# A change to a kernel

A Trainium2 kernel in raw Bass. Each change is traced through the code before it is run; then its result is given, and at the end why.

## The inputs

From the reference program:

~~~python
D_MODEL = 2048
BATCH = 1
SEQ = 256
DEPTH = 1
ATTN_HEADS = 16
ATTN_HEAD_DIM = 128
ATTN_W = ATTN_HEADS * ATTN_HEAD_DIM
SSM_HEADS = 32
SSM_HEAD_DIM = 64
SSM_W = SSM_HEADS * SSM_HEAD_DIM
MIX_W = ATTN_W + SSM_W
SSM_GROUPS = 8
SSM_HEADS_PER_GROUP = SSM_HEADS // SSM_GROUPS
SSM_STATE = 128
CONV_WIDTH = 5
CONV_DIM = SSM_W + 2 * SSM_GROUPS * SSM_STATE
CHUNK = 128
IN_W = 3 * ATTN_W + SSM_W + CONV_DIM + 2 * SSM_HEADS
DILATED_PATTERNS = ((128, 1), (512, 4), (2048, 16))
BLK = 64
NUM_BUCKETS = 32
MAX_DISTANCE = 1024
NEG_INF = -1e30
D_FF = 4 * D_MODEL
EPS = 1e-6
kernel_name = "hybrid_dilated_attn_ssd_block"
_drawn_inputs = setup_inputs
def setup_inputs(seed: int = 0) -> dict:
    key = jax.random.key(seed)
    ks = jax.random.split(key, 20)
    f32 = jnp.float32
    nrm = lambda k, shape, s: jax.random.normal(k, shape, f32) * s
    dt0 = jnp.exp(jax.random.uniform(ks[8], (DEPTH, 2, SSM_HEADS), f32,
                                     math.log(1e-3), math.log(1e-1)))
    return {
        "x": nrm(ks[0], (BATCH, SEQ, D_MODEL), 1.0),
        "norm_mix_g": 1.0 + nrm(ks[1], (DEPTH, D_MODEL), 0.02),
        "w_in": nrm(ks[2], (DEPTH, D_MODEL, IN_W), D_MODEL ** -0.5),
        "q_norm_g": 1.0 + nrm(ks[3], (DEPTH, ATTN_HEAD_DIM), 0.02),
        "k_norm_g": 1.0 + nrm(ks[4], (DEPTH, ATTN_HEAD_DIM), 0.02),
        "rel_bias": nrm(ks[5], (NUM_BUCKETS, ATTN_HEADS), 0.5),
        "conv_w": nrm(ks[6], (DEPTH, CONV_WIDTH, CONV_DIM), CONV_WIDTH ** -0.5),
        "conv_b": nrm(ks[7], (DEPTH, CONV_DIM), 0.01),
        "dt_bias": dt0 + jnp.log(-jnp.expm1(-dt0)),
        "a_log": jnp.log(jax.random.uniform(ks[9], (DEPTH, 2, SSM_HEADS), f32, 1.0, 16.0)),
        "d_skip": 1.0 + nrm(ks[10], (DEPTH, SSM_HEADS), 0.1),
        "ssd_norm_g": 1.0 + nrm(ks[11], (DEPTH, SSM_W), 0.02),
        "w_out": nrm(ks[12], (DEPTH, MIX_W, D_MODEL), MIX_W ** -0.5),
        "norm_mlp_g": 1.0 + nrm(ks[13], (DEPTH, D_MODEL), 0.02),
        "w_up": nrm(ks[14], (DEPTH, D_MODEL, D_FF), D_MODEL ** -0.5),
        "w_down": nrm(ks[15], (DEPTH, D_FF, D_MODEL), D_FF ** -0.5),
    }
def setup_inputs(seed=0):
    import zlib
    import numpy as np
    out = dict(_drawn_inputs(seed))
    spreads = {}
    factors = {'norm_mix_g': 2.921,
     'q_norm_g': 8.0,
     'k_norm_g': 8.0,
     'conv_b': 5.512,
     'ssd_norm_g': 4.533,
     'norm_mlp_g': 3.404}
    for name, (base, spread) in spreads.items():
        noise = np.random.default_rng([zlib.crc32(name.encode()), seed]).standard_normal(out[name].shape)
        drawn = base * np.exp(spread * noise) if base else spread * noise
        out[name] = __import__('jax').numpy.asarray(drawn.astype(out[name].dtype))
    for name, factor in factors.items():
        out[name] = (out[name] * factor).astype(out[name].dtype)
    return out
~~~

## The kernel

This version passes the check below. Parts that the changes do not touch are left out, as marked.

~~~python
import math
from contextlib import ExitStack
import numpy as np
import concourse.bass as bass
from concourse import mybir
P = 128
SEQ, D_MODEL = 256, 2048
HEADS, HEAD_DIM = 16, 128
SSM_HEADS, GROUPS = 32, 8
PER_GROUP = SSM_HEADS // GROUPS
BUCKETS = 32
EPS = 1e-6
PATTERNS = ((128, 1), (512, 4), (2048, 16))
TT = SEQ // P
# ... lines 15 to 18 left out
X_SPLIT = 1280
WIN = 3 * CH
# ... lines 21 to 28 stand in the diff
    nb = BUCKETS // 2
    max_exact = nb // 2
# ... lines 31 to 42 left out
def build(nc, x, norm_mix_g, w_in, q_norm_g, k_norm_g, rel_bias, conv_w, conv_b, dt_bias, a_log,
# ... lines 44 to 46 left out
    ds = bass.ds
# ... lines 48 to 56 left out
    decay_rows = nc.dram_tensor("decay_rows", [64, SEQ], f32).ap()
    with ctx:
# ... lines 59 to 61 left out
        top = [end - 4 * words]
        def place(name, shape, dt=f32, at=None):
            size = 4 * int(np.prod(shape[1:]))
            offset = top[0] if at is None else at
            if at is None:
                top[0] += (size + 31) // 32 * 32
                assert top[0] <= end, (name, top[0], end)
            return nc.alloc_sbuf_tensor_at(name, shape, dt, offset=offset)
# ... lines 70 to 73 left out
        cat_base = top[0]
# ... lines 75 to 78 left out
        raw_at = [top[0] + 4 * KC * UNIT * j for j in range(CH)]
        raw = [place(f"raw{j}", [P, KC, UNIT]) for j in range(CH)]
# ... lines 81 to 88 stand in the diff
        small = place("small", [P, 48])
        halfneg = place("halfneg", [P, 8])
# ... lines 91 to 96 stand in the diff
        rowsA = place("rowsA", [P, P], at=cat_base + 24576)
        rowsB = place("rowsB", [114, P], at=cat_base + 25088)
# ... lines 99 to 103 left out
        rs_diag = place("rs_diag", [P, TT, P], at=phase + 25600)
        xg = [place(f"xg{i}", [P, KC, SEQ], at=phase + 2048 * i) for i in range(2)]
        def at_of(cursor, size):
            offset = cursor[0]
            cursor[0] += size
            return offset
        lo1 = [cat_base + 32768]
        dt_raw = place("dt_raw", [P, KT, 64], at=at_of(lo1, 4096))
        dt_hi = place("dt_hi", [P, KT, 64], f32r, at=at_of(lo1, 4096))
        dt_lo = place("dt_lo", [P, KT, 64], f32r, at=at_of(lo1, 4096))
        lo2 = [cat_base + 32768]
        lo3 = [cat_base]
# ... lines 116 to 131 stand in the diff
        zs = place("zs", [P, 4, SEQ], at=at_of(hi1, 4096))
        conv_in = place("conv_in", [P, 2, 4, SEQ + 4], at=at_of(hi1, 8320))
        assert hi1[0] <= end, (hi1[0], end)
        conv = place("conv", [P, 4, SEQ], at=at_of(lo3, 4096))
        conv_t = place("conv_t", [P, 4, SEQ], at=at_of(lo3, 4096))
        xbc = place("xbc", [P, 4, SEQ], at=at_of(lo3, 4096))
# ... lines 138 to 163 left out
        psum = ctx.enter_context(nc.psum_tensor("psum", [P, 8, UNIT], f32))
        M0, M1 = psum[:, 6, :], psum[:, 7, :]
        def bank_pair(n):
            return psum[:, 2 * n:2 * n + 2, :]
        def tiles(n):
            return bank_pair(n).rearrange("p b (t s) -> p (b t) s", t=2)
        def sem(name):
            return ctx.enter_context(nc.semaphore(name))
        raw_in = [sem(f"raw_in{j}") for j in range(CH)]
        hi_ready, lo_dve, chunk_used = sem("hi_ready"), sem("lo_dve"), sem("chunk_used")
        x_in_s = [sem(f"x_in{t}") for t in range(TT)]
        table_in, ones_rounded, sq_high, sq_low = (sem(n) for n in ("table_in", "ones_rounded", "sq_high", "sq_low"))
        rows_in, relw_in, col_in, dtw_in, dskip_in = (sem(n) for n in (
            "rows_in", "relw_in", "col_in", "dtw_in", "dskip_in"))
        consts, pool_masks = sem("consts"), sem("pool_masks")
        x_sq, x_sq_dve, x_ms, x_rs, rs_diagonal, rs_spread, rs_row_in = (sem(n) for n in (
            "x_sq", "x_sq_dve", "x_ms", "x_rs", "rs_diagonal", "rs_spread", "rs_row_in"))
        params_t, params_ready, rel_done, rel_copied, rel_stored = (sem(n) for n in (
            "params_t", "params_ready", "rel_done", "rel_copied", "rel_stored"))
        xt_done, xg_ready, xh_ready, xl_ready = (sem(n) for n in ("xt_done", "xg_ready", "xh_ready", "xl_ready"))
# ... lines 184 to 198 stand in the diff
        bias_in = [sem(f"bias_in{i}") for i in range(2)]
        qk_transposed, qkT_ready, scores, logits, neg_max, probs, recip, p_normed = (sem(n) for n in (
            "qk_transposed", "qkT_ready", "scores", "logits", "neg_max", "probs", "recip", "p_normed"))
        qkT_high, pT_high = sem("qkT_high"), sem("pT_high")
        p_transposed, pT_ready, pv_done, att_hi, att_lo = (sem(n) for n in (
            "p_transposed", "pT_ready", "pv_done", "att_hi", "att_lo"))
        xres_in, added, squared_mid, mid_step = sem("xres_in"), sem("added"), sem("squared_mid"), sem("mid_step")
        relu_done, relu_squared, hid_hi_s, hid_lo_s, down_added, out_stored = (sem(n) for n in (
            "relu_done", "relu_squared", "hid_hi_s", "hid_lo_s", "down_added", "out_stored"))
        block = ctx.enter_context(nc.Block())
        def positive(count):
            return not isinstance(count, int) or count > 0
# ... lines 211 to 216 left out
        def _(sp):
# ... lines 218 to 228 left out
            def ssd_window(w, m):
                for s in range(WIN):
                    r, j = divmod(s, CH)
                    if r < 2:
# ... lines 233 to 235 left out
                        if m is None and s == 5:
                            sp.dma_start(dt_raw[:, :, :], w_in_v[:, :, COL_DT:COL_DT + 64]).then_inc(dtw_in, 16)
                            sp.dma_start(dtcol[:, 0:1], dt_bias[0].rearrange("d (h o) -> (d h) o", o=1)).then_inc(col_in, 16)
                            sp.dma_start(dtcol[:, 1:2], a_log[0].rearrange("d (h o) -> (d h) o", o=1)).then_inc(col_in, 16)
                            sp.dma_start(dskip_all[:, :], d_skip[0:1, :].broadcast_to([P, SSM_HEADS])).then_inc(dskip_in, 16)
# ... lines 241 to 243 left out
            def load_decay(g):
                src = decay_rows.rearrange("(d h) s -> d h s", d=2)[:, ds(PER_GROUP * g, PER_GROUP), :]
# ... lines 246 to 260 stand in the diff
                    sp.wait_ge(logits, 4 * g + h + 1)
                    sp.dma_start(bias_t[h % 2][:, :].rearrange("p (o j) -> p o j", o=1),
                                 rel_tiles[:, ds(4 * g + h, 1), :]).then_inc(bias_in[h % 2], 16)
            def att_window(a, m, g):
                for s in range(WIN):
                    r, j = divmod(s, CH)
                    load(12 + 3 * a + r, j, [in_cols(j, (COL_Q, COL_K, COL_V)[r] + UNIT * a)])
                    if m is not None:
                        decay_loads(s, None, m)
                    if g is not None:
                        load_bias(s, g)
# ... lines 272 to 314 left out
        def _(pool):
            pool.memset(ident[:, :], 1.0).then_inc(consts, 1)
            pool.memset(ones[:, :], 1.0).then_inc(consts, 1)
            pool.memset(halfneg[:, :], -0.5).then_inc(consts, 1)
            pool.memset(relw[:, :], 1.0).then_inc(consts, 1)
            pool.memset(one_row[:, :], 1.0).then_inc(consts, 1)
            pool.memset(prefix[:, :, 0:1], 0.0).then_inc(consts, 1)
            pool.memset(conv_in[:, :, :, 0:2], 0.0).then_inc(consts, 1)
            pool.memset(conv_in[:, :, :, SEQ + 2:SEQ + 4], 0.0).then_inc(consts, 1)
            pool.memset(dtcol[:, 3:4], 1.0).then_inc(consts, 1)
            pool.memset(mask[:, :, :], 1.0).then_inc(consts, 1)
            pool.wait_ge(consts, 10)
            pool.memset(dtcol[0:32, 3:4], -1.0).then_inc(consts, 1)
# ... lines 328 to 355 stand in the diff
            act.dma_start(relw[0:BUCKETS, :], rel_bias).then_inc(relw_in, 16)
            act.wait_ge(table_in, 1)
            act.wait_ge(x_in_s[0], 16)
            act.activation(squares_act[:, :], x_in[:, 0, :], ACT.Square, accum_out=small[:, 0:1]).then_inc(x_sq, 1)
            act.wait_ge(x_in_s[1], 16)
            act.wait_ge(x_sq, 1)
            act.activation(squares_act[:, X_SPLIT:], x_in[:, 1, X_SPLIT:], ACT.Square, accum_out=small[:, 44:45]).then_inc(x_sq, 1)
            def x_high(R):
                r = R % 8
                act.wait_ge(xg_ready, R + 1)
                act.activation(actT_hi[:, KC * r:KC * r + KC, :], xg[R % 2][:, :, :], ACT.Copy).then_inc(xh_ready, 1)
            def high(U, j):
                act.wait_ge(raw_in[j], 48 * (U + 1))
                act.activation(w_hi[j][:, :, :], raw[j][:, :, :], ACT.Copy).then_inc(hi_ready, 1)
            def high_ahead(U0, s):
                n, j = divmod(s + LEAD, CH)
                high(U0 + n, j)
# ... lines 373 to 419 stand in the diff
                    act.wait_ge(qk_ss, n)
                act.activation(sq_tmp[:, :, :], bank_pair(i), ACT.Square).then_inc(qk_sq, 1)
            def v_copy(a):
                act.wait_ge(chunk_used, WIN * (5 + a))
                act.wait_ge(att_lo, 4 * a + 1)
                act.activation(v_hi[:, :, :], bank_pair(2), ACT.Copy).then_inc(v_high, 1)
            def att_slot(s, g):
                for h in range(4):
                    H = 4 * g + h
# ... lines 429 to 433 left out
                    if s == 6 + 4 * h:
                        act.wait_ge(neg_max, H + 1)
                        for t in range(TT):
                            ins = act.activation(prob[h % 2][:, t, :], prob[h % 2][:, t, :], ACT.Exp,
                                                 bias=soft[:, h % 2, 1, t:t + 1], accum_out=soft[:, h % 2, 2, t:t + 1])
# ... lines 439 to 461 left out
            for s in range(CH - LEAD, WIN):
# ... lines 463 to 466 left out
                if s == 7:
                    act.wait_ge(dt_step, 2)
                    act.activation(dtv["e"][:, :], dtv["e"][:, :], ACT.Exp, scale=-1.0).then_inc(dt_act, 1)
                if s == 8:
                    act.wait_ge(rel_stored, 16)
# ... lines 472 to 504 stand in the diff
                        if s == 2:
                            v_copy(g)
                        att_slot(s, g)
                    if s == 10:
                        qk_square(2 * a, 0, a)
                    if s == 18:
                        qk_square(2 * a + 1, 1, a)
# ... lines 512 to 561 left out
        def _(dve):
            tt_, ts_, stt_ = dve.tensor_tensor, dve.tensor_scalar, dve.scalar_tensor_tensor
# ... lines 564 to 567 left out
            dve.tensor_tensor_reduce(out=squares_dve[:, 0:X_SPLIT], in0=x_in[:, 1, 0:X_SPLIT], in1=x_in[:, 1, 0:X_SPLIT],
                                     scale=1.0, scalar=0.0, op0=ALU.mult, op1=ALU.add,
# ... lines 570 to 603 left out
            def x_low(R):
                r = R % 8
                dve.wait_ge(xh_ready, R + 1)
                tt_(actT_lo[:, KC * r:KC * r + KC, :], xg[R % 2][:, :, :],
                    actT_hi[:, KC * r:KC * r + KC, :].bitcast(f32), ALU.subtract).then_inc(xl_ready, 1)
            def low(U, j):
                dve.wait_ge(hi_ready, CH * U + j + 1)
                tt_(w_lo[j][:, :, :], raw[j][:, :, :], w_hi[j][:, :, :].bitcast(f32), ALU.subtract).then_inc(lo_dve, 1)
# ... lines 612 to 660 stand in the diff
                    ins = stt_(gate_t[:, c, :], xbc[:, c, :], dskip[:, ds(2 * G + c, 1)],
                               M0[:, SEQ * c:SEQ * (c + 1)], ALU.mult, ALU.add)
                ins.then_inc(m0_free, 1)
                dve.wait_ge(m0_free, G + 2)
                dve.wait_ge(z_ready, m + 1)
# ... lines 666 to 681 stand in the diff
                dve.wait_ge(normed, G + 1)
                dve.wait_ge(ssd_hi, G + 1)
                for c in range(2):
                    k = ds(KT + 2 * G + c, 1)
                    ins = stt_(cat_lo[:, k, :], gate_n[:, c:c + 1, :], parB[:, ds(96 + 2 * G + c, 1)],
                               cat_hi[:, k, :].bitcast(f32), ALU.mult, ALU.subtract)
                ins.then_inc(ssd_lo, 1)
# ... lines 689 to 723 stand in the diff
                sq = sq_tmp[:, :, :].rearrange("p t (h e) -> p (t h) e", e=HEAD_DIM)
                dve.tensor_reduce(qk_s[:, 0, :], sq, axis=AX.X, op=ALU.add).then_inc(qk_ss, 1)
                dve.wait_ge(qk_ss, n + 1)
                ts_(qk_s[:, 1, :], qk_s[:, 0, :], 1.0 / HEAD_DIM, EPS, ALU.mult, ALU.add).then_inc(qk_ms, 1)
            def qk_norm(n, i, a):
                dve.wait_ge(qk_rs, n + 1)
                if positive(4 * a):
# ... lines 731 to 734 left out
            def att_slot(s, g):
# ... lines 736 to 738 left out
                for h in range(4):
                    H = 4 * g + h
# ... lines 741 to 826 left out
            def dt_sums():
# ... lines 828 to 830 left out
                F, B = slice(0, 32), slice(32, 64)
                for c in range(TT):
                    ts_(dt_rows[F, c, :], prefix[F, c, 1:P + 1], -1.0, None, ALU.mult)
                    ts_(dt_rows[B, c, :], prefix[B, c, 0:P], -1.0, None, ALU.mult)
                    dve.tensor_copy(dt_rows[:, 3 + c, :], soft_dt[:, P * c:P * (c + 1)])
                ts_(dt_rows[F, 2, :], prefix[F, 0, 1:P + 1], -1.0, prefix[F, 0, P:P + 1], ALU.mult, ALU.add)
# ... lines 837 to 842 stand in the diff
                if 6 <= s < 9:
                    dt_softplus(s - 5)
                if s == 9:
# ... lines 846 to 865 stand in the diff
                    if g is not None:
                        att_slot(s, g)
                    for i in range(2):
                        if s == 10 + 8 * i:
                            qk_sum(2 * a + i)
                        if s == 12 + 8 * i:
                            qk_norm(2 * a + i, i, a)
# ... lines 873 to 941 left out
        def _(pe):
            def mm(o, lhsT, rhs, first, last, **kw):
                return pe.matmul(o, lhsT, rhs, start=first, stop=last, **kw)
# ... lines 945 to 967 left out
            def rows_round(R):
                r = R % 8
                bank = (M0, M1)[R % 2]
                if positive(R - 1):
                    pe.wait_ge(xg_ready, R - 1)
                for kk in range(KC):
                    for t in range(TT):
                        k = KC * r + kk
                        src = (x_in[:, t, P * k:P * k + P] if R < 8 else
# ... lines 977 to 1015 stand in the diff
                    if s == h:
                        pe.wait_ge(qk_normed, 2 * g + 2)
                        if h == 0:
                            pe.wait_ge(m0_free, 9)
                            pe.wait_ge(logits, 4 * g + 2)
                        if h == 1:
                            pe.wait_ge(m1_free, 9)
                            pe.wait_ge(att_lo, 4 * g + 1)
                        if h > 1:
                            pe.wait_ge(qkT_ready, H - 1)
# ... lines 1026 to 1058 left out
            pe.wait_ge(pool_masks, 1)
            pe.wait_ge(consts, 11)
            pe.wait_ge(rows_in, 128)
            pe.transpose(M0[:, 0:P], rowsA[:, :], ident[:, :])
            pe.transpose(M0[:, P:P + 114], rowsB[:, :], ident[0:114, 0:114]).then_inc(params_t, 1)
            pe.wait_ge(params_ready, 2)
            for R in range(3):
                if R == 0:
                    pe.wait_ge(x_in_s[0], 16)
# ... lines 1068 to 1074 stand in the diff
                    ins.then_inc(rs_spread, 1)
            def dt_unit():
                pe.wait_ge(xg_ready, 8)
                pe.wait_ge(dt_lo_ready, 1)
                for k in range(KT):
                    for n, (w, a) in enumerate(((dt_hi, actT_lo), (dt_lo, actT_hi), (dt_hi, actT_hi))):
                        ins = mm(M0[0:64, 0:SEQ], w[:, k, :], a[:, k, :], k == 0 and n == 0, k == KT - 1 and n == 2)
                ins.then_inc(dt_done, 1)
            for s in range(WIN):
# ... lines 1084 to 1089 left out
                if s == 5:
                    pe.wait_ge(relw_in, 32)
                    pe.wait_ge(xg_ready, 8)
                    mm(M1[0:HEADS, :], relw[:, :], reltab[:, :], True, True).then_inc(rel_done, 1)
                if s == 6:
                    dt_unit()
                if s == 13:
                    pe.wait_ge(rel_copied, 1)
                    pe.wait_ge(dt_step, DT_STEPS)
# ... lines 1099 to 1104 stand in the diff
                    if j == 0:
                        if r < 2:
                            pe.wait_ge(xbc_in, 2 * (w - 1) + r + 1)
# ... lines 1108 to 1111 left out
            def att_window(a, m, g):
                for s in range(WIN):
                    r, j = divmod(s, CH)
                    if j == 0:
                        if m is not None:
                            pe.wait_ge((xbc_in, xbc_in, z_ready)[r], (7, 8, 4)[r])
                        elif r < 2:
                            pe.wait_ge(qk_normed, 2 * (a - 1) + r + 1)
                        else:
# ... lines 1121 to 1127 stand in the diff
                ssd_window(w, w - 1)
            att_window(0, 3, None)
            with pe.Fori(1, 4) as a:
                att_window(a, None, a - 1)
# ... lines 1132 to 1200 left out
~~~

## The check

Each version is built for the chip and then run in the instruction-level simulator with its race detector on. The run must end, and the outputs must be finite and agree with the reference within bounds. A version can fail by a data race, a semaphore race, a deadlock, NaN or inf, wrong values, a read of memory that it has not written, or a refusal by the build. The simulator fills memory that was never written with NaN and refuses most reads of bytes that still belong to an earlier tile.

## Change 1, to the kernel above

~~~diff
--- before.py
+++ after.py
@@ -21,8 +21,10 @@
 LEAD = 5
 COL_Q, COL_K, COL_V, COL_Z, COL_X = 0, 2048, 4096, 6144, 8192
 COL_B, COL_C, COL_DT = 10240, 11264, 12288
-GROUP_SLOT = (0, 12)
-CONV_SLOTS = {0: (0, 1), 1: (2,), 6: (3,), 7: (4,)}
+GROUP_SLOT = (-4, 8, 20)
+DECAY_SLOTS = {6: 0, 7: 1, 8: 2, 11: 3}
+CONV_SLOTS = {3: ((1, 0, 2),), 4: ((1, 2, 4),), 5: ((2, 0, 2),), 6: ((2, 2, 4), (3, 0, 2)), 7: ((3, 2, 4), (4, 0, 2)),
+              9: ((4, 2, 4),)}
 DT_STEPS = 21
 ROW = 384
 def t5_bucket(rel):
@@ -81,8 +83,9 @@
         w_lo = [place(f"w_lo{j}", [P, KC, UNIT], f32r, at=raw_at[j]) for j in range(CH)]
         w_hi = [place(f"w_hi{j}", [P, KC, UNIT], f32r) for j in range(CH)]
         ident = place("ident", [P, P])
+        ones_at = top[0]
         ones = place("ones", [P, P])
-        ones_r = place("ones_r", [P, P], f32r)
+        ones_r = place("ones_r", [P, P], f32r, at=ones_at)
         parA = place("parA", [P, P])
         parB = place("parB", [P, 114])
         gqk = place("gqk", [P, 1])
@@ -91,6 +94,7 @@
         dskip = place("dskip", [P, 16])
         dskip_all = place("dskip_all", [P, SSM_HEADS])
         tokp = place("tokp", [P, 5, 64])
+        tokn = place("tokn", [P, 2, 64])
         phase = top[0]
         x_in = place("x_in", [P, TT, D_MODEL], at=cat_base)
         squares_act = place("squares_act", [P, D_MODEL], at=cat_base + 16384)
@@ -116,16 +120,16 @@
         gate_t = place("gate_t", [P, 2, SEQ], at=at_of(lo2, 2048))
         gate = place("gate", [P, 2, SEQ], at=at_of(lo2, 2048))
         gate_sq = place("gate_sq", [P, 2, SEQ], at=at_of(lo2, 2048))
-        xtok = place("xtok", [P, TT, SEQ], at=at_of(lo2, 2048))
-        mean_sq = place("mean_sq", [P, SEQ], at=at_of(lo2, 1024))
-        log_ms = place("log_ms", [P, SEQ], at=at_of(lo2, 1024))
+        xdt_f = place("xdt_f", [P, TT, SEQ], at=at_of(lo2, 2048))
+        norm_diag = place("norm_diag", [P, TT, P], at=at_of(lo2, 1024))
         rnorm = place("rnorm", [P, SEQ], at=at_of(lo2, 1024))
-        newton = place("newton", [P, SEQ], at=at_of(lo2, 1024))
         sq_hi = place("sq_hi", [P, 2, SEQ], f32r, at=cat_base + 32768)
-        sq_lo = place("sq_lo", [P, 2, SEQ], f32r, at=lo2[0] - 3072)
+        sq_lo = place("sq_lo", [P, 2, SEQ], f32r, at=at_of(lo2, 2048))
+        norm_ms, norm_root = small[:, 32:34], small[:, 34:36]
         gate_n = gate_t
         hi1 = [phase + 4096]
-        mask = place("mask", [P, 6, P], at=at_of(hi1, 3072))
+        xdt_b = place("xdt_b", [P, TT, SEQ], at=at_of(hi1, 2048))
+        mask = place("mask", [P, 5, P], at=at_of(hi1, 2560))
         cbm = place("cbm", [P, 6, P], at=at_of(hi1, 3072))
         mix = [place(f"mix{i}", [P, 6, P], at=at_of(hi1, 3072)) for i in range(PER_GROUP)]
         decay = place("decay", [P, 2, PER_GROUP, SEQ], at=at_of(hi1, 8192))
@@ -184,15 +188,16 @@
         dt_hi_ready, dt_lo_ready, dt_done, dt_act, dt_step, dt_tok, decay_stored = (sem(n) for n in (
             "dt_hi_ready", "dt_lo_ready", "dt_done", "dt_act", "dt_step", "dt_tok", "decay_stored"))
         m0_free, m1_free = sem("m0_free"), sem("m1_free")
-        xbc_in, conv_step, conv_tanh, xbc_ready = (sem(n) for n in (
-            "xbc_in", "conv_step", "conv_tanh", "xbc_ready"))
+        xbc_in, conv_first, conv_step, conv_tanh, xbc_ready = (sem(n) for n in (
+            "xbc_in", "conv_first", "conv_step", "conv_tanh", "xbc_ready"))
         decay_in = sem("decay_in")
-        args_ready, decays_ready, scaled, mix_ready, y_done = (sem(n) for n in (
-            "args_ready", "decays_ready", "scaled", "mix_ready", "y_done"))
+        args_ready, decays_ready, mix_ready, y_done = (sem(n) for n in (
+            "args_ready", "decays_ready", "mix_ready", "y_done"))
         x_transposed, xtok_ready, cb_done, cb_masked = (sem(n) for n in (
             "x_transposed", "xtok_ready", "cb_done", "cb_masked"))
-        gated, gate_squared, norm_summed, ln_ready, rn_ready, newton_step, normed, ssd_hi, ssd_lo = (sem(n) for n in (
-            "gated", "gate_squared", "norm_summed", "ln_ready", "rn_ready", "newton_step", "normed", "ssd_hi", "ssd_lo"))
+        gated, gate_squared, norm_summed, ms_ready, root_ready, diag_ready, norm_spread, rn_ready = (sem(n) for n in (
+            "gated", "gate_squared", "norm_summed", "ms_ready", "root_ready", "diag_ready", "norm_spread", "rn_ready"))
+        normed, ssd_hi, ssd_lo = sem("normed"), sem("ssd_hi"), sem("ssd_lo")
         z_tanh, z_ready = sem("z_tanh"), sem("z_ready")
         qk_sq, qk_ss, qk_ms, qk_rs, qk_normed, v_high, v_low = (sem(n) for n in (
             "qk_sq", "qk_ss", "qk_ms", "qk_rs", "qk_normed", "v_high", "v_low"))
@@ -246,15 +251,15 @@
                 for d in range(2):
                     sp.dma_start(decay[:, d], src[d:d + 1].broadcast_to([P, PER_GROUP, SEQ])).then_inc(decay_in, 16)
             def decay_loads(s, w, m):
-                if s == 13 and m is not None:
-                    sp.wait_ge(args_ready, 8 * m + 4)
+                if s == 2 and m is not None:
+                    sp.wait_ge(decays_ready, 8 * m + 4)
                     load_decay(2 * m + 1)
-                if s == 23 and w is not None:
-                    if positive(w):
-                        sp.wait_ge(args_ready, 8 * w)
-                    else:
-                        sp.wait_ge(decay_stored, 32)
+                if s == 14 and m is not None and w is not None:
+                    sp.wait_ge(decays_ready, 8 * w)
                     load_decay(2 * w)
+                if s == 20 and m is None:
+                    sp.wait_ge(decay_stored, 32)
+                    load_decay(0)
             def load_bias(s, g):
                 if s in (10, 14, 18, 22):
                     h = (s - 10) // 4
@@ -328,28 +333,34 @@
             pool.wait_ge(consts, 11)
             pool.affine_select(out=ident[:, :], in_=ident[:, :], compare_op=ALU.is_equal, fill=0.0, base=0,
                                pattern=[[-1, P]], channel_multiplier=1).then_inc(pool_masks, 1)
-            for i in (0, 2):
-                pool.affine_select(out=mask[:, i, :], in_=mask[:, i, :], compare_op=ALU.is_ge, fill=0.0, base=0,
-                                   pattern=[[1, P]], channel_multiplier=-1).then_inc(pool_masks, 1)
-            for i in (3, 5):
+            for i in (1, 4):
                 pool.affine_select(out=mask[:, i, :], in_=mask[:, i, :], compare_op=ALU.is_ge, fill=0.0, base=0,
                                    pattern=[[-1, P]], channel_multiplier=1).then_inc(pool_masks, 1)
+            pool.affine_select(out=mask[:, 2, :], in_=mask[:, 2, :], compare_op=ALU.is_ge, fill=0.0, base=0,
+                               pattern=[[1, P]], channel_multiplier=-1).then_inc(pool_masks, 1)
             pool.wait_ge(x_ms, 1)
             pool.tensor_tensor(small[:, 4:6], small[:, 2:4], halfneg[:, 0:2], ALU.pow).then_inc(x_rs, 1)
             def qk_root(n):
                 pool.wait_ge(qk_ms, n + 1)
                 pool.tensor_tensor(qk_s[:, 2, :], qk_s[:, 1, :], halfneg[:, :], ALU.pow).then_inc(qk_rs, 1)
-            def att_window(a):
+            def norm_root_of(G):
+                pool.wait_ge(ms_ready, G + 1)
+                pool.tensor_tensor(norm_root, norm_ms, halfneg[:, 0:2], ALU.pow).then_inc(root_ready, 1)
+            with pool.Fori(1, 4) as w:
+                norm_root_of(2 * (w - 1))
+                norm_root_of(2 * (w - 1) + 1)
+            for n in range(2):
+                norm_root_of(6 + n)
+                qk_root(n)
+            with pool.Fori(1, 4) as a:
                 qk_root(2 * a)
                 qk_root(2 * a + 1)
-            att_window(0)
-            with pool.Fori(1, 4) as a:
-                att_window(a)
         @block.scalar
         def _(act):
             act.dma_start(x_in[:, 1, :].rearrange("p (n c) -> p n c", c=UNIT), x_v[:, 1]).then_inc(x_in_s[1], 16)
             act.wait_ge(consts, 2)
             act.activation(squares_act[:, 0:1], ones[:, 0:1], ACT.Square).then_inc(table_in, 1)
+            act.wait_ge(table_in, 1)
             act.activation(ones_r[:, :], ones[:, :], ACT.Copy).then_inc(ones_rounded, 1)
             act.dma_start(reltab[:, :], bias_table).then_inc(relw_in, 16)
             act.wait_ge(consts, 4)
@@ -373,47 +384,67 @@
             def xbc_copy(G, i, w):
                 act.wait_ge(chunk_used, WIN * w + CH * (i + 1))
                 if not isinstance(G, int) or G > 1:
-                    act.wait_ge(conv_step, 20 * (G - 1))
+                    act.wait_ge(conv_step, 16 * (G - 1))
                 act.wait_ge(consts, 8)
                 act.activation(conv_in[:, i, :, 2:2 + SEQ], tiles(i), ACT.Copy).then_inc(xbc_in, 1)
             def z_tanh_of(m):
                 act.wait_ge(chunk_used, WIN * (m + 1))
                 act.wait_ge(gated, 2 * m + 1)
                 act.activation(zs[:, :, :], tiles(2), ACT.Tanh, scale=0.5).then_inc(z_tanh, 1)
-            def head_exp(H, h):
+            def decays(G, h):
+                H, w = 4 * G + h, mix[h]
+                act.wait_ge(decay_in, 32 * (G + 1))
+                act.wait_ge(y_done, H + 1)
+                f, b = ds(H, 1), ds(32 + H, 1)
+                for k, (d, l, src, col) in enumerate(((1, 1, 1, b), (0, 1, 1, f), (1, 0, 0, b), (0, 0, 0, f))):
+                    ins = act.activation(w[:, 1 + k, :], decay[:, d, h, P * l:P * l + P], ACT.Relu,
+                                         bias=tokn[:, src, col], scale=-1.0)
+                ins.then_inc(args_ready, 1)
+                act.activation(w[:, 0, :], decay[:, 1, h, 0:P], ACT.Exp, bias=tokp[:, 2, b])
+                act.activation(w[:, 5, :], decay[:, 0, h, P:2 * P], ACT.Exp, bias=tokp[:, 2, f])
                 act.wait_ge(args_ready, H + 1)
-                act.activation(mix[h][:, :, :], mix[h][:, :, :], ACT.Exp).then_inc(decays_ready, 1)
+                act.activation(w[:, 1:5, :], w[:, 1:5, :], ACT.Exp, scale=-1.0).then_inc(decays_ready, 1)
+            def conv_first_of(G, i):
+                act.wait_ge(xbc_in, G + 1)
+                act.wait_ge(params_ready, 8)
+                if positive(G):
+                    act.wait_ge(xbc_ready, G)
+                for c in range(4):
+                    tile = 2 * G + c if c < 2 else (16 + G if c == 2 else 24 + G)
+                    ins = act.activation(conv[:, c, :], conv_in[:, i, c, 0:SEQ], ACT.Identity,
+                                         scale=parA[:, ds(tile, 1)], bias=parB[:, ds(32 + tile, 1)])
+                ins.then_inc(conv_first, 1)
             def conv_tanh_of(G):
-                act.wait_ge(conv_step, 20 * (G + 1))
+                act.wait_ge(conv_step, 16 * (G + 1))
                 act.activation(conv_t[:, :, :], conv[:, :, :], ACT.Tanh).then_inc(conv_tanh, 1)
+            def next_group(G, i, k):
+                if k == 2:
+                    conv_first_of(G, i)
+                if k in DECAY_SLOTS:
+                    decays(G, DECAY_SLOTS[k])
+                if k == 10:
+                    conv_tanh_of(G)
             def ssd_slot(s, m, more=True):
                 for i, o in enumerate(GROUP_SLOT):
                     G, k = 2 * m + i, s - o
-                    if k in (0, 1):
-                        for h in (2 * k, 2 * k + 1):
-                            head_exp(4 * G + h, h)
-                    if k == 2:
-                        act.wait_ge(x_transposed, G + 1)
-                        act.activation(xtok[:, :, :], M0.rearrange("p (t s) -> p t s", t=2), ACT.Copy)\
-                            .then_inc(xtok_ready, 1)
-                    if k == 8:
+                    if not 0 <= k < 16 or (i == 2 and not more):
+                        continue
+                    if k == 9:
                         act.wait_ge(gated, G + 2)
                         act.activation(gate_sq[:, :, :], gate[:, :, :], ACT.Square).then_inc(gate_squared, 1)
                         act.wait_ge(gate_squared, G + 1)
                         act.activation(sq_hi[:, :, :], gate_sq[:, :, :], ACT.Copy).then_inc(sq_high, 1)
-                    if k == 8 and (i == 0 or more):
-                        conv_tanh_of(G + 1)
-                    if k == 10:
-                        act.wait_ge(m1_free, G + 2)
-                        act.activation(log_ms[:, :], mean_sq[:, :], ACT.Ln).then_inc(ln_ready, 1)
-                        act.wait_ge(ln_ready, G + 1)
-                        act.activation(rnorm[:, :], log_ms[:, :], ACT.Exp, scale=-0.5).then_inc(rn_ready, 1)
-                    if k == 11:
+                    if k == 12:
+                        act.wait_ge(norm_spread, G + 1)
+                        act.activation(rnorm[:, :], M1[:, 0:SEQ], ACT.Copy).then_inc(m1_free, 1)
+                    if k == 13:
                         act.wait_ge(normed, G + 1)
                         for c in range(2):
                             ins = act.activation(cat_hi[:, ds(KT + 2 * G + c, 1), :], gate_n[:, c:c + 1, :], ACT.Copy,
                                                  scale=parB[:, ds(96 + 2 * G + c, 1)])
                         ins.then_inc(ssd_hi, 1)
+                    if i == 0 or (i == 1 and more):
+                        next_group(G + 1, 1 - i, k)
             def qk_square(n, i, a):
                 act.wait_ge(chunk_used, WIN * (4 + a) + CH * (i + 1))
                 if positive(n):
@@ -472,33 +503,39 @@
                     act.dma_start(rel_tiles.rearrange("p h j -> h p j"),
                                   bass.AP(rel_rows.tensor, P - 1, [[512, HEADS], [-1, P], [1, ROW]]))\
                         .then_inc(rel_stored, 16)
-                if s == 12:
+                if s == 11:
                     act.wait_ge(dt_step, 20)
                     act.dma_start(decay_rows[0:32, :].rearrange("h (c s) -> h c s", c=TT),
                                   prefix[0:32, :, 1:P + 1]).then_inc(decay_stored, 16)
                     act.dma_start(decay_rows[32:64, :].rearrange("h (c s) -> h c s", c=TT),
                                   prefix[32:64, :, 0:P]).then_inc(decay_stored, 16)
+                if s == 9:
+                    xbc_copy(0, 0, 0)
+                if s == 17:
+                    xbc_copy(1, 1, 0)
                 if s == 10:
-                    xbc_copy(0, 0, 0)
+                    conv_first_of(0, 0)
                 if s == 18:
-                    xbc_copy(1, 1, 0)
-                if s == GROUP_SLOT[1] + 8:
                     conv_tanh_of(0)
+                if s == 17:
+                    act.wait_ge(m1_free, 1)
+                if 17 <= s < 21:
+                    decays(0, s - 17)
             def ssd_window(w, m):
                 for s in range(WIN):
                     high_ahead(3 * w, s)
-                    if s == 2:
+                    if s == 0:
                         z_tanh_of(m)
                     ssd_slot(s, m)
-                    if s == 10:
+                    if s == 9:
                         xbc_copy(2 * w, 0, w)
-                    if s == 18:
+                    if s == 17:
                         xbc_copy(2 * w + 1, 1, w)
             def att_window(a, m, g):
                 for s in range(WIN):
                     high_ahead(12 + 3 * a, s)
                     if m is not None:
-                        if s == 2:
+                        if s == 0:
                             z_tanh_of(m)
                         ssd_slot(s, m, False)
                     if g is not None:
@@ -612,49 +649,39 @@
             def low_ahead(U0, s):
                 n, j = divmod(s + LEAD, CH)
                 low(U0 + n, j)
-            def decay_args(G, h):
-                H, w, rows = 4 * G + h, mix[h], decay
-                dve.wait_ge(decay_in, 32 * (G + 1))
-                dve.wait_ge(y_done, H + 1)
-                f, b = ds(H, 1), ds(32 + H, 1)
-                for k, (d, l, src, col) in enumerate((
-                        (0, 0, 0, f), (0, 1, 2, f), (0, 1, 1, f), (1, 0, 0, b), (1, 0, 2, b), (1, 1, 1, b))):
-                    ins = ts_(w[:, k, :], rows[:, d, h, P * l:P * l + P], tokp[:, src, col], 0.0, ALU.add, ALU.min)
-                ins.then_inc(args_ready, 1)
+            def scale_x(G):
+                dve.wait_ge(x_transposed, G + 1)
+                for n, (xdt, H) in enumerate(((xdt_f, 4 * G), (xdt_b, 32 + 4 * G))):
+                    dt = tokp[:, 3:5, ds(H, PER_GROUP)].rearrange("p t (h o) -> p t h o", o=1)\
+                        .broadcast_to([P, TT, PER_GROUP, 64])
+                    ins = tt_(xdt[:, :, :].rearrange("p t (h e) -> p t h e", e=64),
+                              M0.rearrange("p (t h e) -> p t h e", t=TT, e=64), dt, ALU.mult)
+                ins.then_inc(xtok_ready, 1)
             def mix_head(G, h):
                 H, w = 4 * G + h, mix[h]
                 dve.wait_ge(decays_ready, H + 1)
                 dve.wait_ge(cb_masked, G + 1)
-                for k0, k1, src, col in ((0, 2, 3, H), (2, 3, 4, H), (3, 4, 3, 32 + H), (4, 6, 4, 32 + H)):
-                    ins = stt_(w[:, k0:k1, :], w[:, k0:k1, :], tokp[:, src, ds(col, 1)], cbm[:, k0:k1, :],
-                               ALU.mult, ALU.mult)
-                ins.then_inc(scaled, 1)
-                dve.wait_ge(scaled, H + 1)
-                tt_(w[:, 0:6:5, :], w[:, 0:3:2, :], w[:, 3:6:2, :], ALU.add).then_inc(mix_ready, 1)
-            def convolve(G, i, taps):
-                dve.wait_ge(xbc_in, G + 1)
-                if 0 in taps and positive(G):
-                    dve.wait_ge(xbc_ready, G)
-                for k in taps:
-                    for c in range(4):
+                tt_(w[:, :, :], w[:, :, :], cbm[:, :, :], ALU.mult).then_inc(mix_ready, 1)
+            def convolve(G, i, pieces):
+                dve.wait_ge(conv_first, G + 1)
+                for k, c0, c1 in pieces:
+                    for c in range(c0, c1):
                         tile = 2 * G + c if c < 2 else (16 + G if c == 2 else 24 + G)
                         wt = parA[:, ds(32 * k + tile, 1)] if k < 4 else parB[:, ds(tile, 1)]
-                        src = conv_in[:, i, c, k:k + SEQ]
-                        if k == 0:
-                            ts_(conv[:, c, :], src, wt, parB[:, ds(32 + tile, 1)], ALU.mult, ALU.add)\
-                                .then_inc(conv_step, 1)
-                        else:
-                            dve.wait_ge(conv_step, 20 * G + 4 * (k - 1) + c + 1)
-                            stt_(conv[:, c, :], src, wt, conv[:, c, :], ALU.mult, ALU.add).then_inc(conv_step, 1)
+                        if k > 1:
+                            dve.wait_ge(conv_step, 16 * G + 4 * (k - 2) + c + 1)
+                        stt_(conv[:, c, :], conv_in[:, i, c, k:k + SEQ], wt, conv[:, c, :], ALU.mult, ALU.add)\
+                            .then_inc(conv_step, 1)
             def silu(G):
                 dve.wait_ge(conv_tanh, G + 1)
                 stt_(xbc[:, :, :], conv_t[:, :, :], 1.0, conv[:, :, :], ALU.add, ALU.mult).then_inc(xbc_ready, 1)
             def mask_cb(G):
                 dve.wait_ge(cb_done, G + 1)
                 cb = M1.rearrange("p (t l) -> p t l", l=P)
-                for k0, k1, b in ((0, 2, 0), (2, 3, 3), (3, 4, 0), (4, 6, 2)):
-                    ins = tt_(cbm[:, k0:k1, :], cb[:, b:b + k1 - k0, :], mask[:, k0:k1, :], ALU.mult)
-                ins.then_inc(cb_masked, 1)
+                blocks = cbm[:, :, :].rearrange("p (a b) l -> p a b l", b=2)
+                tt_(blocks[:, 0:3:2], cb.rearrange("p (a b) l -> p a b l", b=2),
+                    mask[:, 0:4, :].rearrange("p (a b) l -> p a b l", b=2), ALU.mult)
+                tt_(cbm[:, 2:4, :], cb[:, 1:3, :], mask[:, 2:5:2, :], ALU.mult).then_inc(cb_masked, 1)
             def gate_group(G, i, m):
                 dve.wait_ge(y_done, 4 * G + 8)
                 for c in range(2):
@@ -666,16 +693,14 @@
                 tt_(gate[:, :, :], gate_t[:, :, :], zs[:, 2 * i:2 * i + 2, :], ALU.mult).then_inc(gated, 1)
             def group_mean(G):
                 dve.wait_ge(norm_summed, G + 1)
-                ts_(mean_sq[:, :], M1[:, 0:SEQ], 1.0 / (4 * 256), EPS, ALU.mult, ALU.add).then_inc(m1_free, 1)
+                ts_(norm_ms, M1[:, 0:2 * TT:2], 1.0 / (4 * 256), EPS, ALU.mult, ALU.add).then_inc(ms_ready, 1)
+            def group_diag(G):
+                dve.wait_ge(root_ready, G + 1)
+                for t in range(TT):
+                    ins = ts_(norm_diag[:, t, :], ident[:, :], norm_root[:, t:t + 1], None, ALU.mult)
+                ins.then_inc(diag_ready, 1)
             def group_norm(G):
-                dve.wait_ge(rn_ready, G + 1)
-                stt_(newton[:, :], rnorm[:, :], -0.5, rnorm[:, :], ALU.mult, ALU.mult).then_inc(newton_step, 1)
-                dve.wait_ge(newton_step, 3 * G + 1)
                 dve.wait_ge(m1_free, G + 2)
-                tt_(newton[:, :], newton[:, :], mean_sq[:, :], ALU.mult).then_inc(newton_step, 1)
-                dve.wait_ge(newton_step, 3 * G + 2)
-                stt_(rnorm[:, :], newton[:, :], 1.5, rnorm[:, :], ALU.add, ALU.mult).then_inc(newton_step, 1)
-                dve.wait_ge(newton_step, 3 * G + 3)
                 rb = rnorm[:, :].rearrange("p (o s) -> p o s", o=1).broadcast_to([P, 2, SEQ])
                 tt_(gate_n[:, :, :], gate[:, :, :], rb, ALU.mult).then_inc(normed, 1)
             def group_low(G):
@@ -689,35 +714,41 @@
             def z_silu(m):
                 dve.wait_ge(z_tanh, m + 1)
                 stt_(zs[:, :, :], zs[:, :, :], 1.0, tiles(2), ALU.add, ALU.mult).then_inc(z_ready, 1)
-            def next_group(G, k):
-                if k == 9:
+            def next_group(G, i, k):
+                if k in CONV_SLOTS:
+                    convolve(G, i, CONV_SLOTS[k])
+                if k == 11:
                     silu(G)
-                if 8 <= k < 12:
-                    decay_args(G, k - 8)
+            def ssd_first(s, m):
+                if s - GROUP_SLOT[0] == 11:
+                    group_mean(2 * m)
+                if s - GROUP_SLOT[1] == 11:
+                    group_mean(2 * m + 1)
             def ssd_slot(s, m, more=True):
                 for i, o in enumerate(GROUP_SLOT):
                     G, k = 2 * m + i, s - o
-                    if k == 2:
+                    if not 0 <= k < 16 or (i == 2 and not more):
+                        continue
+                    if k == 1:
                         mask_cb(G)
+                        scale_x(G)
                     if 2 <= k < 6:
                         mix_head(G, k - 2)
                     if k == 8:
                         gate_group(G, i, m)
-                    if k == 8:
+                    if k == 9:
                         dve.wait_ge(sq_high, G + 1)
                         tt_(sq_lo[:, :, :], gate_sq[:, :, :], sq_hi[:, :, :].bitcast(f32), ALU.subtract)\
                             .then_inc(sq_low, 1)
-                    if k == 9:
-                        group_mean(G)
-                    if k == 10:
+                    if k == 11:
+                        group_diag(G)
+                    if k == 12:
                         group_norm(G)
-                    if k == 11:
+                    if k == 14:
                         group_low(G)
-                    if k in CONV_SLOTS and (i == 0 or more):
-                        convolve(G + 1, 1 - i, CONV_SLOTS[k])
-                    if i == 0 or more:
-                        next_group(G + 1, k)
-                if s == 2:
+                    if i == 0 or (i == 1 and more):
+                        next_group(G + 1, 1 - i, k)
+                if s == 1:
                     z_silu(m)
             def qk_sum(n):
                 dve.wait_ge(qk_sq, n + 1)
@@ -837,6 +868,7 @@
                 then_step(ts_(dt_rows[B, 2, :], prefix[B, 1, 0:P], -1.0, prefix[B, 0, P:P + 1], ALU.mult, ALU.subtract))
             def dt_tokens():
                 dve.wait_ge(dt_tok, 1)
+                ts_(tokn[:, :, :].rearrange("p a h -> p (a h)"), M1[:, 0:128], -1.0, None, ALU.mult)
                 dve.tensor_copy(tokp[:, :, :].rearrange("p a h -> p (a h)"), M1[:, 0:320]).then_inc(m1_free, 1)
             for s in range(CH - LEAD, WIN):
                 low_ahead(0, s)
@@ -846,20 +878,24 @@
                     dt_sums()
                 if s == 14:
                     dt_tokens()
-                if s - GROUP_SLOT[1] in CONV_SLOTS:
-                    if s - GROUP_SLOT[1] == 0:
-                        dve.wait_ge(params_ready, 8)
-                    convolve(0, 0, CONV_SLOTS[s - GROUP_SLOT[1]])
-                next_group(0, s - GROUP_SLOT[1])
-            dve.wait_ge(pool_masks, 5)
-            dve.wait_ge(m1_free, 1)
-            dve.wait_ge(params_ready, 8)
+                next_group(0, 0, s - GROUP_SLOT[1])
+                if s == 21:
+                    dve.wait_ge(pool_masks, 4)
+                    dve.wait_ge(m1_free, 1)
+                    dve.wait_ge(params_ready, 8)
+                    mask_cb(0)
+                    scale_x(0)
+                if s > 21:
+                    mix_head(0, s - 22)
             def ssd_window(w, m):
                 for s in range(WIN):
+                    ssd_first(s, m)
                     low_ahead(3 * w, s)
                     ssd_slot(s, m)
             def att_window(a, m, g):
                 for s in range(WIN):
+                    if m is not None:
+                        ssd_first(s, m)
                     low_ahead(12 + 3 * a, s)
                     if m is not None:
                         ssd_slot(s, m, False)
@@ -977,39 +1013,50 @@
                                acc[:, k // 4, t, P * (k % 4):P * (k % 4) + P])
                         ins = pe.transpose(bank[:, SEQ * kk + P * t:SEQ * kk + P * t + P], src, ident[:, :])
                 ins.then_inc(xt_done, 1)
-            def ssd_slot(s, m):
+            def group_products(G):
+                pe.wait_ge(xbc_ready, G + 1)
+                pe.wait_ge(m0_free, G + 1)
+                for t in range(TT):
+                    for c in range(2):
+                        ins = pe.transpose(M0[:, SEQ * t + P * c:SEQ * t + P * c + P],
+                                           xbc[:, c, P * t:P * t + P], ident[:, :])
+                ins.then_inc(x_transposed, 1)
+                pe.wait_ge(m1_free, G + 1)
+                for t in range(TT):
+                    ins = mm(M1[:, SEQ * (1 - t):SEQ * (2 - t)], xbc[:, 2, P * t:P * t + P], xbc[:, 3, :], True, True)
+                ins.then_inc(cb_done, 1)
+            def ssd_slot(s, m, more=True):
                 for i, o in enumerate(GROUP_SLOT):
                     G, k = 2 * m + i, s - o
-                    if k == 1:
-                        pe.wait_ge(xbc_ready, G + 1)
-                        pe.wait_ge(m0_free, G + 1)
-                        for t in range(TT):
-                            for c in range(2):
-                                ins = pe.transpose(M0[:, SEQ * t + P * c:SEQ * t + P * c + P],
-                                                   xbc[:, c, P * t:P * t + P], ident[:, :])
-                        ins.then_inc(x_transposed, 1)
-                        pe.wait_ge(m1_free, G + 1)
-                        for t in range(TT):
-                            ins = mm(M1[:, SEQ * t:SEQ * (t + 1)], xbc[:, 2, P * t:P * t + P], xbc[:, 3, :], True, True)
-                        ins.then_inc(cb_done, 1)
+                    if i == 2 and not more:
+                        continue
+                    if k == 0:
+                        group_products(G)
                     if k in (5, 7):
                         pe.wait_ge(xtok_ready, G + 1)
                         pe.wait_ge(mix_ready, 4 * G + k - 3)
-                        for t in range(TT):
-                            for h in (k - 5, k - 4):
-                                ins = mm(M0[64 * (h % 2):64 * (h % 2) + 64, SEQ * (h // 2):SEQ * (h // 2 + 1)],
-                                         xtok[:, t, 64 * h:64 * h + 64], mix[h][:, 4 * t:4 * t + 2, :],
-                                         t == 0, t == TT - 1)
-                                if t == TT - 1:
-                                    ins.then_inc(y_done, 1)
-                    if k == 9:
+                        for h in (k - 5, k - 4):
+                            rows, ch = slice(64 * (h % 2), 64 * (h % 2) + 64), slice(64 * h, 64 * h + 64)
+                            c0 = SEQ * (h // 2)
+                            both, second, first = slice(c0, c0 + SEQ), slice(c0 + P, c0 + SEQ), slice(c0, c0 + P)
+                            mm(M0[rows, both], xdt_f[:, 0, ch], mix[h][:, 4:6, :], True, False)
+                            mm(M0[rows, both], xdt_b[:, 1, ch], mix[h][:, 0:2, :], False, False)
+                            mm(M0[rows, second], xdt_f[:, 1, ch], mix[h][:, 2, :], False, False)
+                            mm(M0[rows, first], xdt_b[:, 0, ch], mix[h][:, 3, :], False, True).then_inc(y_done, 1)
+                    if k == 10:
                         pe.wait_ge(sq_low, G + 1)
                         pe.wait_ge(ones_rounded, 1)
                         pe.wait_ge(cb_masked, G + 1)
-                        for c in range(2):
-                            mm(M1[:, 0:SEQ], ones_r[:, :], sq_lo[:, c, :], c == 0, False)
-                            ins = mm(M1[:, 0:SEQ], ones_r[:, :], sq_hi[:, c, :], False, c == 1)
+                        for t in range(TT):
+                            for n, (sq, c) in enumerate(((sq_lo, 0), (sq_lo, 1), (sq_hi, 0), (sq_hi, 1))):
+                                ins = mm(M1[:, 2 * t:2 * t + 2], sq[:, c, P * t:P * t + P], ones_r[:, 0:2], n == 0, n == 3)
                         ins.then_inc(norm_summed, 1)
+                    if k == 11:
+                        pe.wait_ge(diag_ready, G + 1)
+                        pe.wait_ge(ms_ready, G + 1)
+                        for t in range(TT):
+                            ins = mm(M1[:, P * t:P * (t + 1)], ones[:, :], norm_diag[:, t, :], True, True)
+                        ins.then_inc(norm_spread, 1)
             def att_slot(s, g):
                 for h in range(4):
                     H = 4 * g + h
@@ -1068,7 +1115,7 @@
                     pe.wait_ge(x_in_s[1], 16)
                 rows_round(R)
                 if R == 0:
-                    pe.wait_ge(consts, 2)
+                    pe.wait_ge(ones_rounded, 1)
                     pe.wait_ge(rs_diagonal, 2)
                     for t in range(TT):
                         ins = mm(bank_pair(2)[:, 0, P * t:P * (t + 1)], ones[:, :], rs_diag[:, t, :], True, True)
@@ -1099,6 +1146,8 @@
                     for i in range(5):
                         ins = pe.transpose(M1[:, 64 * i:64 * i + 64], dt_rows[:, i, :], ident[0:64, 0:64])
                     ins.then_inc(dt_tok, 1)
+                if s == 20:
+                    group_products(0)
             def ssd_window(w, m):
                 for s in range(WIN):
                     r, j = divmod(s, CH)
@@ -1121,7 +1170,7 @@
                             pe.wait_ge(v_low, a)
                     chunk_by_tokens(12 + 3 * a + r, j, r, actT_hi, actT_lo, 0)
                     if m is not None:
-                        ssd_slot(s, m)
+                        ssd_slot(s, m, False)
                     if g is not None:
                         att_slot(s, g)
             with pe.Fori(1, 4) as w:
~~~

### Trace

1. Hunks in order.
   - `GROUP_SLOT` goes from `(0, 12)` to `(-4, 8, 20)`. `DECAY_SLOTS` is new and `CONV_SLOTS` now holds pieces at keys 3, 4, 5, 6, 7, 9.
   - `ones_r` is placed on `ones`. `tokn`, `xdt_f`, `xdt_b` and `norm_diag` are new, `xtok`, `mean_sq`, `log_ms` and `newton` go, and `mask` has 5 blocks.
   - Semaphores: `conv_first`, `ms_ready`, `root_ready`, `diag_ready`, `norm_spread` are added; `scaled`, `ln_ready`, `newton_step` are removed.
   - SP: decay loads wait on `decays_ready` at slots 2, 14 and 20.
   - Pool: three mask selects, and `norm_root_of`.
   - ACT: `decays`, `conv_first_of`, `next_group`, a new `ssd_slot` and new prologue slots.
   - DVE: `scale_x`, `mix_head`, `convolve`, `mask_cb`, `group_mean`, `group_diag`, a new `ssd_slot` and prologue.
   - PE: `group_products`, four matmuls per head, token sums and spread on M1.

2. `ones_r` over `ones`: does a reader see a half-rounded tile? ACT waits `table_in` before rounding in place. PE's first printed use of `ones` waits `ones_rounded`, and 1.0 stays 1.0 under rounding. The printed accesses are ordered.

3. Masks. Increments of `pool_masks` are ident 1, blocks 1 and 4, then block 2: 4 in all, matching `dve.wait_ge(pool_masks, 4)`. M1 now holds cb blocks 0,1 = source chunk 1 (l 0, 1) and 2,3 = source chunk 0. `blocks[:, 0:3:2]` fills cbm 0,1,4,5 under masks 0..3 (ones, backward, forward, ones). `cbm[:, 2:4]` takes cb 1,2 under masks 2 and 4 (forward, backward). `decays` uses the same six meanings. PE pairs `xdt_f[:, 0]` with 4:6, `xdt_b[:, 1]` with 0:2, `xdt_f[:, 1]` with 2 and `xdt_b[:, 0]` with 3. Consistent.

4. Decay arithmetic. Relu of `-decay + tokn`, then Exp with scale -1, equals exp(min(decay + tokp, 0)), because `tokn` is the negated M1 columns 0:128. Blocks 0 and 5 skip the clamp; `dt_rows` block 2 adds the rest of chunk 0 in the forward rows and subtracts the whole of chunk 0's sum in the backward rows, so neither argument is positive. The arithmetic agrees.

5. PSUM flags in the four matmuls. Head 0 writes rows 0:64, columns 0:256, with `first` True, then accumulates into the same columns. Head 2 later starts in the same bank and rows, columns 256:512. The Trainium skill's PSUM page says a starting matmul clears bits over the bank and the written quadrants, but not data. Head 0's group has already ended in issue order, so its sum survives.

6. Slot arithmetic with the offset -4. WIN is 24: KC is 2 (two 256-wide tiles fill a bank in `rows_round`), D_MODEL/128 = 16 k-tiles make CH = 8, and the chunk counts at slots 10 and 18 agree. In `ssd_slot`, `k = s - o`.
   - i = 0 (o = -4): s = 0..11 give k = 4..15.
   - i = 1 (o = 8): s = 8..23 give k = 0..15.
   - i = 2 (o = 20): s = 20..23 give k = 0..3.
   So the early slots of even groups run as i = 2 of the preceding window, and DVE does run `mask_cb`, `scale_x` and `mix_head` heads 0,1 there. PE runs `group_products` at k = 0 there too. For group 0 the prologue supplies these at s = 20..23.

7. Do the lookahead pieces for group G + 1 get the same treatment? Both ACT and DVE end with `if i == 0 or (i == 1 and more): next_group(G + 1, 1 - i, k)`. With i = 1 the target is 2m + 2, even, and k = 2 falls at s = 10: `conv_first_of` runs. With i = 0 the target is 2m + 1, odd, and k starts at 4, so `if k == 2: conv_first_of(G, i)` would need s = -2. With i = 2, k = 2 and 3 do occur at s = 22 and 23, but the condition excludes i = 2. The only other printed call is `conv_first_of(0, 0)` in the prologue. The name is introduced by this diff, so unchanged hidden lines cannot call it. `conv_first_of` therefore never runs for an odd group.

8. Does DVE notice? Its odd-group `CONV_SLOTS[3]` piece is skipped as well, for the same reason. But k = 4 is reached: window w = 1, m = 0, s = 0, i = 0 calls `next_group(1, 1, 4)`, hence `convolve(1, 1, ((1, 2, 4),))`, whose first line is `dve.wait_ge(conv_first, G + 1)`, a wait for 2. `conv_first` stands at 1, from group 0 alone.

9. Could a later increment bring 2 and turn this into wrong values instead? The next increment is ACT's `conv_first_of(2, 0)` at i = 1, k = 2, s = 10 of the same window. Before that, ACT issues the i = 0 slots: at s = 5 (k = 9), `act.wait_ge(gated, G + 2)` needs the gate DVE makes at k = 8, s = 4. At s = 6 (k = 10), `conv_tanh_of(1)` waits `conv_step` for 32. Group 0 supplies 16 and group 1 only DVE taps issued behind its blocked wait. Further, `conv_first_of(2)` itself waits `xbc_ready` for 2, which comes from `silu(1)` at DVE slot 7. Every path to the second increment sits behind DVE's blocked queue. The cycle is DVE on `conv_first`, ACT on DVE.

10. Can other engines release it? Only ACT increments `conv_first`. PE at s = 1 can finish heads 0 and 1 since `mix_head(0, 0)` and `(0, 1)` ran in the prologue, raising `y_done`, but that gives ACT no path past the s = 5 and s = 6 waits. The loads go on only as far as their buffers allow.

11. Remaining places, briefly. `norm_diag`, `norm_ms` and `norm_root` each have a writer and a wait (`ms_ready`, `root_ready`, `diag_ready`, `norm_spread`). Pool's eight roots are six in its loop plus two, each of these two with a qk root behind it, and the other qk roots follow. The DVE operand `M1[:, 0:2 * TT:2]` is a single PSUM input, and Pool's pow operands lie in `small` and `halfneg`, in SBUF. Among the prologue waits for `decays(0, h)` are `decay_in` 32 and `m1_free` 1, supplied by slots 20 and 14. No certain fault is met in the printed lines ahead of the wait in step 8.

12. Weighing: the missing odd-group `conv_first_of` is certain on every schedule and is met in the first slot of the first SSD window. The lost k = 3 tap would matter only had the run gone on. The forecast is a hang, with DVE waiting on `conv_first` for 2 and ACT behind DVE.

Verdict before the run: it deadlocks (chance of passing: 3 in 100).

### Result

The version read memory that it had not written, or went out of bounds.

~~~text
RuntimeError: Attempt to read data for sbuf tensor ones_81 (id: 39) accessed memory that's potentially conflicting with
  - ones_r_82 (line 71, 
~~~

## Trying a fix

The message refuses a read through `ones_81` (id 39), whose bytes conflict with `ones_r_82`; it is cut after "line 71". The change gave `ones_r` the offset `ones_at`. ACT rounds `ones` in place and raises `ones_rounded`; PE then waits for that count and reads `ones[:, :]` for `rs_diag`, and later for `norm_diag`, under the older tensor's name. Step 2 checked order and value only. A repair must make later reads name `ones_r` as f32. Binding the name once for PE covers both printed reads and likely left-out ones, and keeps the shared space. Steps 7 and 8 also hold: odd groups lack slots 2 and 3 of their lookahead, so `conv_first` stays short. Those slots belong at `i == 2`, and for group 1 in the prologue.

~~~diff
--- before.py
+++ after.py
@@ -444,6 +444,6 @@
                                                  scale=parB[:, ds(96 + 2 * G + c, 1)])
                         ins.then_inc(ssd_hi, 1)
-                    if i == 0 or (i == 1 and more):
-                        next_group(G + 1, 1 - i, k)
+                    if i != 1 or more:
+                        next_group(G + 1, (i + 1) % 2, k)
             def qk_square(n, i, a):
                 act.wait_ge(chunk_used, WIN * (4 + a) + CH * (i + 1))
@@ -522,4 +522,5 @@
                 if 17 <= s < 21:
                     decays(0, s - 17)
+                next_group(1, 1, s - GROUP_SLOT[2])
             def ssd_window(w, m):
                 for s in range(WIN):
@@ -747,6 +748,6 @@
                     if k == 14:
                         group_low(G)
-                    if i == 0 or (i == 1 and more):
-                        next_group(G + 1, 1 - i, k)
+                    if i != 1 or more:
+                        next_group(G + 1, (i + 1) % 2, k)
                 if s == 1:
                     z_silu(m)
@@ -888,4 +889,5 @@
                 if s > 21:
                     mix_head(0, s - 22)
+                next_group(1, 1, s - GROUP_SLOT[2])
             def ssd_window(w, m):
                 for s in range(WIN):
@@ -977,4 +979,5 @@
         @block.tensor
         def _(pe):
+            ones = ones_r[:, :].bitcast(f32)
             def mm(o, lhsT, rhs, first, last, **kw):
                 return pe.matmul(o, lhsT, rhs, start=first, stop=last, **kw)
~~~

PE reads the bytes under the name of their last writer, after `ones_rounded`. Slots 22 and 23 now supply the first tap and the `CONV_SLOTS[3]` piece of each odd group, so `conv_step` gains 16 per group; `xbc_copy` at 17 and `silu` at 19 come earlier. The risks are a left-out reader of `ones` on another engine, and the moved tiles `mask`, `cbm` and `mix` meeting prologue tiles whose placement is not printed. A pass is somewhat more likely than not. Chance of passing: 56 in 100.

The patched version passed the check.

The run confirms that both cures together pass; neither was run alone, and the patched version was not run on a chip. For `ones` the patch changes only the name that PE reads by, so that part satisfies the checker with the same bytes and order. The lookahead hunks supply missing work and cure the hang that the code shows. Nothing is given up. The try's "must" is too strong: bytes of its own for `ones_r`, as before the change, would also keep `ones` readable, if room for them were made in the layout. That left-out PE lines read `ones` stays a guess.

## Why change 1 failed

The check refuses most reads through a tile's name once another tile has been written on its bytes and the first has not been written there again, even where the wait makes the order certain and the value is unchanged. Before the change `ones_r` had bytes of its own, so `ones` stayed readable throughout. ACT's in-place copy remains in the passing version; there `ones` is read before `ones_r` takes the bytes.

A chip would not be harmed by PE's read: the code orders it behind the rounding, and 1.0 needs no rounding.

The trace in hindsight. Step 2 went wrong. It asked whether a reader could see a half-rounded tile, found order and value sound, and closed. It never asked under which name PE reads. The wait that it took as protection is what fixes the failing order.

Step 11's claim that no certain fault comes ahead of the `conv_first` wait is therefore false: the `rs_diag` matmul stands in PE's prologue, before any SSD window. Its check of `norm_diag` also passed over the `ones[:, :]` beside it. Step 12's forecast of a hang falls with it. Step 1 has a slip that does not bear on the result: SP's load at slot 20 waits on `decay_stored`, and only those at slots 2 and 14 wait on `decays_ready`.

The hang of steps 7 to 10 follows from the printed code, but no run showed it: the refusal came first, and the patched version has the missing calls.

To carry over. When a change places a second tile on the bytes of a first, look for every later read that still uses the first name after the second is written, with no new write through the first name in between; correct order and equal values do not satisfy this checker.
